# A change to a kernel

A Trainium2 kernel in raw Bass. Each change is traced through the code before it is run; then its result is given, and at the end why.

## The inputs

From the reference program:

~~~python
D_MODEL = 1024
BATCH = 1
SEQ = 256
DEPTH = 2
HEAD_DIM = 64
ROPE_THETA = 10000.0
RMS_EPS = 1e-6
QBLK = 128
NEG_INF = -1e30
GRID_W = 64
NA_HEADS = 8
NA_ROWS = 8
NA_COLS = 16
NA_WIDTH = NA_HEADS * HEAD_DIM
MLA_HEADS = 8
MLA_Q_RANK = 256
MLA_KV_RANK = 128
MLA_NOPE = 64
MLA_ROPE = 32
MLA_V = 64
DIL_PAIRS = ((128, 1), (512, 4), (2048, 16))
DIL_GROUPS = len(DIL_PAIRS)
DIL_HEADS = D_MODEL // HEAD_DIM
D_FF = 4 * D_MODEL
N_EVEN = (DEPTH + 1) // 2
N_ODD = DEPTH // 2
EVEN_IN = 3 * NA_WIDTH + MLA_Q_RANK + MLA_KV_RANK + MLA_ROPE
EVEN_MIX = NA_WIDTH + MLA_HEADS * MLA_V
ODD_IN = DIL_GROUPS * 3 * DIL_HEADS * HEAD_DIM
ODD_MIX = DIL_HEADS * HEAD_DIM
N_A = DEPTH // 2
N_B = DEPTH - N_A
MEM_LEN = 256
MEM_HEADS = 4
MEM_HEAD_DIM = D_MODEL // 8
MEM_WIDTH = MEM_HEADS * MEM_HEAD_DIM
CONV_DIM = D_MODEL
CONV_WIDTH = 3
FOX_HEADS = 8
FOX_HEAD_DIM = D_MODEL // FOX_HEADS
FOX_WIDTH = FOX_HEADS * FOX_HEAD_DIM
D_FF_2 = ((8 * D_MODEL // 3 + 255) // 256) * 256
def setup_inputs(seed=0):
    out = dict(first_inputs(seed))
    for name, value in second_inputs(seed + 1).items():
        if name != "x":
            out[name + "_2"] = value
    return out
def setup_inputs(seed=0):
    import zlib
    import numpy as np
    out = dict(_drawn_inputs(seed))
    spreads = {}
    factors = {'ev_q_norm': 3.533,
     'ffn_norm_2': 3.611,
     'mem_norm_2': 8.0,
     'kv_norm_2': 8.0,
     'final_norm_2': 2.714}
    for name, (base, spread) in spreads.items():
        noise = np.random.default_rng([zlib.crc32(name.encode()), seed]).standard_normal(out[name].shape)
        drawn = base * np.exp(spread * noise) if base else spread * noise
        out[name] = __import__('jax').numpy.asarray(drawn.astype(out[name].dtype))
    for name, factor in factors.items():
        out[name] = (out[name] * factor).astype(out[name].dtype)
    return out
~~~

## The kernel

This version passes the check below. Parts that the changes do not touch are left out, as marked.

~~~python
from contextlib import ExitStack
import numpy as np
import concourse.bass as bass
from concourse import mybir
F32 = mybir.dt.float32
F32R = mybir.dt.float32r
ALU = mybir.AluOpType
ACT = mybir.ActivationFunctionType
AXIS = mybir.AxisListType
P = 128
S = 256
TT = S // P
D = 1024
KD = D // P
CH = 2048
TCOLS = CH // KD
EPS = 1e-6
# ... lines 18 to 22 left out
RUN = S // RES
DIL_W = S + 2 * RUN
FF1, FF2 = 4096, 2816
ROWS, GRID = 4, 64
SLOTS = 6
CONST = {}
# ... lines 29 to 34 left out
NCONST = _at
FIRST = CONST["window"][1]
# ... lines 37 to 44 left out
NGAIN = _at
class Count:
    def __init__(self, sem):
        self.sem, self.n, self.dyn = sem, 0, 0
# ... lines 49 to 53 left out
def repeat(engine, n, body, counts=(), straight=False):
# ... lines 55 to 66 left out
class Plan:
    def __init__(self):
        self.stages, self.g, self.u, self.down = [], 0, 0, 0
    def add(self, kind, name, chunks=0, uses=0, **more):
        st = dict(kind=kind, name=name, g=self.g, u=self.u, n=chunks, down=self.down, **more)
# ... lines 72 to 76 left out
def make_plan(w):
# ... lines 78 to 86 left out
    def natural(name, weight, col, blocks, ncols=512, **more):
        p.add("natural", name, 2 * blocks, blocks, w=weight, col=col, blocks=blocks,
              ncols=ncols, **more)
    def down(name, weight, rows, ncols=D, ks=2, after="x", src="h", **more):
# ... lines 91 to 152 left out
def build_program(nc, a, out):
# ... lines 154 to 171 left out
    with ctx:
        def sb(name, shape, dt=F32):
            return ctx.enter_context(nc.sbuf_tensor(name, shape, dt))
        def sem(name):
            return ctx.enter_context(nc.semaphore(name))
        W_raw = sb("W_raw", [P, 2, CH])
        W_hi = sb("W_hi", [P, 2, CH], F32R)
        W_lo = sb("W_lo", [P, 2, CH], F32R)
        XM = sb("XM", [P, KD, 2, S], F32R)
        XN = sb("XN", [P, KD, 2, S], F32R)
        SX = sb("SX", [P, 2, 2, 2 * S], F32R)
        X = sb("X", [P, TT, D])
        K = sb("K", [P, NCONST])
        G = sb("G", [P, NGAIN])
# ... lines 186 to 188 left out
        ST = sb("ST", [P, 64])
        RR = sb("RR", [P, S])
        U = sb("U", [P, 23040])
        PS = ctx.enter_context(nc.psum_tensor("PS", [P, 8, 512], F32))
# ... lines 193 to 195 left out
        const = lambda name: K[:, CONST[name][0]:CONST[name][1]]
# ... lines 197 to 201 left out
        R = dict(na_qk=2048, na_v=4096, mla_qn=5120, mla_kn=6656, latent=8192, lat_s=9024,
# ... lines 203 to 212 left out
        RB = dict(mem_k0=8192, mem_k1=9216, mem_v0=10240, mem_v1=11264, fox_k=12288,
# ... lines 214 to 217 left out
        RB["mem_q0"], RB["mem_q1"] = RB["fox_q"], RB["mem_k0"]
        T3 = region(RB["sm"], 512)
        GF = region(RB["pt"], D)
        conv_b = region(RB["fox_k"], 1024).rearrange("p (c n) -> p c n", c=2)
        conv_cu = region(RB["fox_k"] + 1024, 2 * (S + 2)).rearrange("p (f t) -> p f t", f=2)
# ... lines 223 to 231 stand in the diff
        raw_tail = sem("raw_tail")
        raw_full = [sem("raw_full0"), sem("raw_full1")]
        w_hi = sem("w_hi")
        w_lo = sem("w_lo")
        chunk_done = sem("chunk_done")
# ... lines 237 to 241 left out
        x_new = sem("x_new")
        n_sq = sem("n_sq")
        n_rstd = sem("n_rstd")
# ... lines 245 to 251 left out
        n_lo = sem("n_lo")
# ... lines 253 to 281 left out
        out_done = sem("out_done")
        def head(what, h):
# ... lines 284 to 297 left out
            if what == "dil":
                pb, blk, pair = 64 * (h % 2), h // 8, h // 2
# ... lines 300 to 320 left out
        x_count = 0
        for st in stages:
# ... lines 323 to 367 left out
                last_norm = st
            st["norm"] = last_norm
            st["n_rows"], st["n_factors"], st["sum0"] = n_rows, n_factors, n_sums
            if st["kind"] == "conv" or st.get("post") == "copy":
# ... lines 372 to 378 stand in the diff
            after["led"] = st["lone"]
            after["raised"] = (st["kind"] == "norm" and st["rows"] and not st["twice"]
                               and st is not stages[0]) or st["kind"] == "fill" or after.get("latents", False)
        last_score, last_pt = {}, {}
        for n, e in enumerate(heads):
            u, i = e["unit"], e["slot"]
            free, taken = e["free"], e["taken"]
            e["o_bank"] = taken if e["G"] == 3 else taken + u % 2
# ... lines 387 to 425 left out
        for n, st in enumerate(stages):
# ... lines 427 to 469 left out
        def after_first(engine, n, body, first=1):
# ... lines 471 to 477 left out
        def _(sp):
            for t in range(TT):
                sp.dma_start(X[:, t, :], a["x"][0, t * P:(t + 1) * P, :]).then_inc(x_in[t], 16)
            def load(g, slot, src, ks, n):
# ... lines 482 to 488 stand in the diff
                    half = NA_H * SLOTS * GRID // 2
                    cols = slice((g - 3) * half, (g - 2) * half)
                    sp.dma_start(region(R["na_bias"] + cols.start, half), a["na_bias"][:, cols]
                                 ).then_inc(bias_in[g - 3], 16)
            for st in stages:
# ... lines 494 to 496 left out
                if st["name"] == "norm_mlp0":
                    sp.dma_start(K[:, FIRST:], a["const"][:, FIRST:]).then_inc(consts_in, 16)
# ... lines 499 to 534 left out
                elif kind == "forget":
                    load(g0, slots[0], w_[:, :, st["col"]:st["col"] + 8], KD, 8)
                elif kind == "down":
                    ks = st["ks"]
                    def body(i):
                        for s in range(2):
                            load(g0 + 2 * i + s, slots[s],
                                 w_[:, bass.ds((2 * i + s) * ks, ks), :], ks, st["ncols"])
                    repeat(sp, n // 2, body)
# ... lines 544 to 553 stand in the diff
            def chunk_ready(g, h=1):
                pe.wait_ge(w_lo, 2 * g + h + 1)
            def acc_free(u):
                if not isinstance(u, int) or u >= 2:
                    pe.wait_ge(acc_read, u - 1)
            def wT(tile, slot, k, fb):
                return tile[:, slot, k * TCOLS + fb * P:k * TCOLS + (fb + 1) * P]
            both_halves = lambda xn, k: xn[:, k, :, :].rearrange("p a t -> p (a t)")
            def up_chunk(g, u, slot, pair, xn=XN, first=True, between=None,
# ... lines 563 to 566 left out
                steps = [(fb, k) for fb in range(2) for k in range(KD)]
                for fb, k in sorted(steps, key=lambda x: x[1]) if by_k else steps:
# ... lines 569 to 573 left out
                    if fb == 0 and first and xn is XN and k % 2 == 0:
                        pe.wait_ge(n_lo, xn_ready + k // 2 + 1)
# ... lines 576 to 580 left out
                    else:
                        mm(bank[:, S:], wT(W_lo, slot, k, fb), xn[:, k, 0, :],
                           start=False, stop=False)
                        last = mm(bank, wT(W_hi, slot, k, fb), both, start=False,
                                  stop=k == KD - 1)
                last.then_inc(chunk_done, 1)
            def three(bank, xh, xl, wh, wl, start, stop):
# ... lines 588 to 606 stand in the diff
                if st["fill"]["what"] == "k":
                    up_chunk(g, u, g % 2, u % 2, XM, between=between, at=(0, 3))
                    return
                chunk_ready(g)
                acc_free(u)
                pe.wait_ge(xm_done, 4)
                for t in range(TT):
                    for k in range(KD):
# ... lines 615 to 621 left out
            def down_chunk(st, g, staged, slot, first, final, tiles=range(TT), last_half=True):
                pe.wait_ge(st_lo, staged)
                ncols, ks_n = st["ncols"], st["ks"]
                by_half = (ncols, ks_n) == (D, 2)
                chunk_ready(g, 0 if by_half or ks_n * ncols <= CH // 2 else 1)
                for t in tiles:
                    steps = [(ks, b) for ks in range(ks_n) for b in range(2)]
# ... lines 629 to 652 left out
            def turn(st):
                for b in range(4):
                    if st["x0"]:
                        pe.wait_ge(x_new, st["x0"] - (1 if b < 2 else 0))
                    elif b == 0:
                        pe.wait_ge(x_in[0], 16)
                        pe.wait_ge(x_in[1], 16)
                    turn_rows(X, b)
            def spread(st):
                pe.wait_ge(n_rstd, 2 * st["norm"]["i"] + (4 if st["norm"]["twice"] else 2))
                pe.wait_ge(n_lo, xn_ready + 4)
# ... lines 664 to 728 left out
            def open_attention(st):
# ... lines 730 to 732 left out
                if st["name"] == "even":
                    pe.wait_ge(x_new, uq["x0"] + 4)
# ... lines 735 to 751 left out
                                  region(src + t * 768 + h * 96, 96), ident)
                last.then_inc(mla_t, 1)
            pe.wait_ge(warm, 1)
            def idle_work(n):
                for _ in range(n):
# ... lines 757 to 763 stand in the diff
                if kind == "norm":
                    if st["fill"] and not st["again"]:
                        fill_chunk(st, lambda: turn(st))
                    else:
                        if st["x0"] and not st["fill"]:
                            acc_free(u0)
                            for _ in range(3):
                                mm(PS[:, 2 * pairs[0], :], XN[:, 0, 0, 0:P], both_halves(XN, 0),
# ... lines 772 to 778 stand in the diff
                elif kind == "fill":
                    fill_chunk(st)
                elif kind == "mem_turn":
                    turn_memory(st["blocks"])
                elif kind in ("up", "glu"):
                    def body(i, ss=(0, 1)):
                        for s in ss:
                            opens = s == 1 and st.get("next_attend")
                            between, at = opens and (lambda: open_attention(opens)), (0, 4)
                            if st["raised"] and starts(i, s - 1 if n > 1 else 0):
                                between, at = (lambda: spread(st)), (1, 0)
                            if s == 1 and sums_in(st, i):
                                between, at = turn_sums, (1, 0)
                            up_chunk(g0 + 2 * i + s, u0 + 2 * i + s, slots[s], pairs[s],
                                     first=s == 0 and (starts(i) or not st["raised"]),
                                     between=between, at=at, by_k=st["led"] and starts(i, s))
# ... lines 795 to 798 left out
                elif kind == "conv":
                    for c in range(n):
                        up_chunk(g0 + c, u0 + c, (g0 + c) % 2, (u0 + c) % 2, first=c == 0,
                                 between=(lambda: spread(st)) if c == 1 else None, at=(1, 0))
                elif kind == "natural":
                    for b in range(st["blocks"]):
# ... lines 805 to 811 left out
                        for c in range(2):
                            opens = c == 0 and st.get("next_attend")
                            between = {1: lambda: open_attention(opens)} if opens else {}
                            if st["dest"] == "na_v" and c == 1:
                                between = {1: turn_queries}
# ... lines 817 to 823 stand in the diff
                        if q >= 2:
                            pe.wait_ge(rope_kept, 4 * i + b - 1)
                        for pr in range(4):
                            for t in range(TT):
# ... lines 828 to 832 left out
                    def body(i, opens=None):
                        for b in range(6):
                            acc_free(u0 + 6 * i + b)
                            for c in range(2):
                                between = {}
                                if opens and (b, c) == (5, 0):
                                    between = {1: lambda: open_attention(opens)}
                                if opens and (b, c) == (5, 1):
                                    between = {t: (lambda u: lambda: scores(u))(opens["units"][1 + t])
                                               for t in range(TT)}
                                if starts(i) and (b, c) == (0, 1):
                                    between = {1: lambda: spread(st)}
# ... lines 845 to 861 left out
                elif kind == "down":
# ... lines 863 to 872 left out
                    if n == 1:
                        if st["name"] == "uq":
                            pe.wait_ge(x_new, st["x0"])
# ... lines 876 to 975 left out
        def _(act):
            A = nc.scalar.activation
            def split_hi(g, slot, hs=(0, 1)):
                if not isinstance(g, int) or g >= 2:
                    act.wait_ge(chunk_done, g - 1)
                act.wait_ge(raw_full[slot], raw_count(g, slot))
                for h in hs:
                    A(W_hi[:, slot, halves(h)], W_raw[:, slot, halves(h)],
                      ACT.Copy).then_inc(w_hi, 1)
            def ahead(g, slot):
                if not isinstance(g, int) or g + 1 < G_TOTAL:
                    split_hi(g + 1, 1 - slot)
            def cross(g, u, pair, times=1.0):
                act.wait_ge(chunk_done, g + 1)
                if not isinstance(u, int) or u >= 2:
# ... lines 991 to 1003 stand in the diff
                    if st["i"] + again:
                        act.wait_ge(n_rstd, 2 * (st["i"] + again))
                    A(junk[:, t, n], src[:, t, n], ACT.Square, scale=D ** -0.5,
                      accum_out=ST[:, 2 * t + b:2 * t + b + 1]).then_inc(n_sq, 1)
            def keep_rows(st):
                act.wait_ge(r_rows, st["n_rows"])
                A(RR[:], PS[:, 4, 0:S], ACT.Copy, scale=st["norm"]["times"]).then_inc(r_kept, 1)
            def round_xs(st, dst, bank, blocks):
                for b in blocks:
                    act.wait_ge(n_tr, 4 * st["turn"] + b + 1)
                    for k in (2 * b, 2 * b + 1):
                        last = A(tokens_out(st, dst[:, k, 0, :]),
                                 tokens_in(st, PS[:, bank + b, (k % 2) * S:(k % 2 + 1) * S]),
                                 ACT.Copy, scale=G[:, st["gain"] + k:st["gain"] + k + 1])
                    last.then_inc(n_hi, 1)
# ... lines 1019 to 1021 left out
            def stage_hi(st, j, g, slot, early=False):
# ... lines 1023 to 1037 left out
                A(SX[:, slot, 0, 0:st["ks"] * S], down_src(st, j), ACT.Copy).then_inc(st_hi, 1)
            def exps(n):
                e = heads[n]
                act.wait_ge(s_soft, n + 1)
                for t in range(TT):
                    src = e["probs"] if e["bias"] else e["scores"]
                    A(e["probs"][:, e["cols"][t]], src[:, e["cols"][t]], ACT.Exp,
                      bias=e["mx"][:, t:t + 1], scale=-1.0 if e["bias"] else e["scale"],
                      accum_out=e["z"][:, t:t + 1]).then_inc(s_exp, 1)
            def keep_pt(n, parts=None):
                e = heads[n]
                for g in range(e["parts"]) if parts is None else parts:
                    act.wait_ge(s_pt, e["group"][g])
                    if e["pt_free"] > 0:
# ... lines 1052 to 1068 stand in the diff
                    if st["fill"]:
# ... lines 1070 to 1079 stand in the diff
                        if g0 == 0:
                            split_hi(1, 1)
                            square(st, 0)
                    if not st["again"]:
                        square(st, 1)
                    if st["lone"] and g0:
                        split_hi(g0 + 1, slots[1], (1,))
# ... lines 1087 to 1097 left out
                elif kind in ("up", "conv", "natural"):
                    def body(i, ss=(0, 1)):
                        for s in ss:
                            if st.get("dest") == "na_v" and s == 1:
                                act.wait_ge(mla_t, 4)
                                A(region(R["mla_qT"], 2048)[0:96, :],
                                  PS[0:96, 4:8, :].rearrange("p b n -> p (b n)"),
                                  ACT.Copy).then_inc(mla_a, 1)
# ... lines 1106 to 1142 left out
                elif kind == "glu":
                    def body(i):
                        for s in range(2):
                            if not (st["led"] and starts(i, s)):
                                ahead(g0 + 2 * i + s, slots[s])
                            if s == 0 and sums_in(st, i):
                                act.wait_ge(f_a, 2)
                                A(f_abs, f_abs, ACT.Ln, bias=1.0).then_inc(f_a, 1)
                            if st.get("sums") and isinstance(i, int) and i + s == 1:
                                A(ST[:, 60 + i:61 + i], G[:, 0:1], ACT.Silu)
                            if s == 1:
# ... lines 1154 to 1157 left out
                                A(T3, T1, ACT.Silu).then_inc(silu_out, 1)
                            cross(g0 + 2 * i + s, u0 + 2 * i + s, pairs[s])
                    if st.get("sums"):
                        act.wait_ge(f_v, 1)
                        A(f_abs, f_abs, ACT.Exp, scale=-1.0).then_inc(f_a, 1)
# ... lines 1163 to 1167 left out
                elif kind == "dilated_in":
                    def keep(i, b):
                        act.wait_ge(rope_tr, 4 * i + b + 1)
                        at = i * DIL_SIZE + (DIL0 + (b // 2) * 2048 + (b % 2) * 1024)
                        A(U[:, bass.ds(at, 1024)],
                          PS[:, 4 + 2 * (b % 2):6 + 2 * (b % 2), :].rearrange("p b n -> p (b n)"),
                          ACT.Copy).then_inc(rope_kept, 1)
# ... lines 1175 to 1231 left out
                elif kind == "attend":
# ... lines 1233 to 1240 left out
                    if st["name"] == "even":
                        keep_unit(us[0])
                        act.wait_ge(chunk_done, g0)
                        A(region(R["na_v"] + 512, 512), PS[:, st["taken"] + 1, :], ACT.Copy,
                          scale=rstd_of(1)).then_inc(v_kept, 1)
# ... lines 1246 to 1254 left out
                    elif st["name"] == "dilated":
                        act.wait_ge(chunk_done, g0)
                        for t in (1, 0):
                            A(region(DIL0 + 2 * DIL_SIZE + 4096 + 1024 + t * 512, 512)[0:RUN, :],
                              PS[RUN:P, st["taken"] + t, :], ACT.Copy,
                              scale=rope_rstd(t)[RUN:P, :]).then_inc(v_kept, 1)
# ... lines 1261 to 1286 left out
        def _(dve):
# ... lines 1288 to 1293 left out
            def split_lo(g, slot, hs=(0, 1)):
                for h in hs:
                    dve.wait_ge(w_hi, 2 * g + h + 1)
                    V.tensor_tensor(W_lo[:, slot, halves(h)], W_raw[:, slot, halves(h)],
                                    W_hi[:, slot, halves(h)], ALU.subtract).then_inc(w_lo, 1)
# ... lines 1299 to 1324 left out
            def soft(n):
# ... lines 1326 to 1331 left out
                if e["bias"] is None and e["scale"] == 1.0:
                    V.tensor_reduce(e["mx"], sc, AXIS.X, ALU.max, negate=True).then_inc(s_soft, 1)
                    return
                if e["bias"] is None:
                    link(V.tensor_reduce(e["mx"], sc, AXIS.X, ALU.max, negate=True))
                    V.tensor_scalar(e["mx"], e["mx"], e["scale"], None,
                                    ALU.mult).then_inc(s_soft, 1)
# ... lines 1339 to 1341 left out
                for t in range(TT):
                    cols = e["cols"][t]
                    if e["bias"] == "na":
                        add = region(R["na_bias"] + (e["h"] * SLOTS + 2 - 2 * t) * GRID, S)
                    elif e["bias"] == "dil":
                        add = const("dil")[:, t * DIL_W:(t + 1) * DIL_W]
                    else:
                        add = region(fox_bias_at[e["h"]] + t * P, cols.stop - cols.start)
# ... lines 1350 to 1375 left out
            def rope32(dst, x, t, h, complete=False):
# ... lines 1377 to 1381 left out
                V.tensor_tensor(m1, x, tab(cos, 0, 32), ALU.mult)
                V.tensor_tensor(m2[:, :, 0:16], x[:, :, 16:32], tab(sin, 0, 16), ALU.mult)
                link(V.tensor_tensor(m2[:, :, 16:32], x[:, :, 0:16], tab(sin, 16, 32), ALU.mult))
                last = V.tensor_tensor(dst, m1, m2, ALU.add)
                last.then_inc(mla_p, 1) if complete else link(last)
            def scale_latents():
# ... lines 1388 to 1393 stand in the diff
                for t in range(TT):
                    V.tensor_scalar(lat_s[:, t * 384:t * 384 + 256], lat[:, t * 416:t * 416 + 256],
                                    ST[:, 4 + t:5 + t], None, ALU.mult)
                    last = V.tensor_scalar(lat_s[:, t * 384 + 256:t * 384 + 384],
                                           lat[:, t * 416 + 256:t * 416 + 384],
                                           ST[:, 6 + t:7 + t], None, ALU.mult)
                last.then_inc(mla_p, 1)
            def fox_mask(part):
                dve.wait_ge(ck_in, 32)
                for t, hs in (((0, range(6)), (0, range(6, 8))), ((1, range(3)),), ((1, range(3, 6)),),
# ... lines 1404 to 1409 left out
                    mask = const("causal")[:, t * S:t * S + n_keys].unsqueeze(1)
                    last = V.tensor_tensor(dst, mask.to_broadcast([P, len(hs), n_keys]), ck, ALU.subtract)
                last.then_inc(fox_masked, 1)
            def window_bias(hs):
                dve.wait_ge(bias_in[hs[0] // 4], 16)
                rows = len(hs) * SLOTS
                view = region(R["na_bias"] + hs[0] * SLOTS * GRID, rows * GRID).rearrange(
# ... lines 1417 to 1422 stand in the diff
                    for b in range(2):
# ... lines 1424 to 1430 stand in the diff
                if st["raised"]:
                    rows_at = st["n_rows"]
                if kind == "mem_rows":
                    for t in range(TT):
                        dve.wait_ge(n_rstd, 2 * mem_i + t + 1)
                        V.tensor_scalar(MEM_S[:, t, :], MEM[:, t, :], ST[:, 2 * t:2 * t + 1], None,
                                        ALU.mult).then_inc(n_scaled, 1)
                elif kind == "mem_scale":
# ... lines 1439 to 1453 stand in the diff
                        ahead(g0, slots[0])
                        for b in range(4) if kind == "norm" else ():
                            rest_xs(st, XN, 4 + b, b).then_inc(n_lo, 1)
                    if st.get("twice"):
                        dve.wait_ge(gain_in, 16)
                        dve.wait_ge(n_tr, 4 * st["turn"] + 4)
                        scale_x(st, rstd_of)
# ... lines 1461 to 1475 left out
                elif kind == "up":
# ... lines 1477 to 1479 left out
                    def body(i, ss=(0, 1)):
                        for s in ss:
# ... lines 1482 to 1495 left out
                            else:
                                if starts(i, s):
                                    dve.wait_ge(n_sq, 4 * (st["norm"]["i"] + 1))
# ... lines 1499 to 1501 left out
                                V.scalar_tensor_tensor(dst, T1, 0.0, T1, ALU.max,
                                                       ALU.mult).then_inc(h_done, 1)
# ... lines 1504 to 1507 left out
                elif kind == "glu":
                    def body(i):
# ... lines 1510 to 1522 left out
                        V.tensor_tensor(T1.rearrange("p (f t) -> p f t", f=2),
                                        T1.rearrange("p (f t) -> p f t", f=2),
                                        RR[:].unsqueeze(1).to_broadcast([P, 2, S]),
                                        ALU.mult).then_inc(gate_scaled, 1)
# ... lines 1527 to 1532 left out
                        if sums_in(st, i):
                            dve.wait_ge(f_turn, 1)
                            V.tensor_copy(ST[:, 32:48], PS[:, 4, 0:16]).then_inc(f_col, 1)
                        dve.wait_ge(acc_read, u0 + 2 * i + 2)
                        dve.wait_ge(silu_out, st["silu0"] + i + 1)
                        V.tensor_tensor(U[:, bass.ds(H0 + i * 512, 512)], T3, T2,
                                        ALU.mult).then_inc(h_done, 1)
                    after_first(dve, n // 2, body, 6 if st.get("sums") else 1)
                elif kind == "natural":
                    ncols = st["ncols"]
                    for b in range(st["blocks"]):
# ... lines 1544 to 1553 left out
                        dve.wait_ge(n_rstd, 2 * st["norm"]["i"] + 2)
# ... lines 1555 to 1661 left out
                elif kind == "down":
# ... lines 1663 to 1675 left out
                    for t in range(TT):
                        y = PS[:, 4 + 2 * t:6 + 2 * t, :].rearrange("p b n -> p (b n)")
                        if st["after"] == "x":
                            for b in range(2):
# ... lines 1680 to 1688 left out
                                V.scalar_tensor_tensor(X[:, t, h], y[:, h],
                                                       factor_of(t) if st.get("factor") else 1.0,
                                                       X[:, t, h], ALU.mult, ALU.add).then_inc(x_new, 1)
                            continue
                        if st["after"] == "kv":
# ... lines 1694 to 1700 left out
                            V.tensor_copy(region(R["mla_v"] + t * 512, 512)
                                          .rearrange("p (h d) -> p h d", h=8),
                                          yh[:, :, 64:128]).then_inc(x_new, 2)
                    if st["after"] == "q":
                        for t in range(TT):
                            dve.wait_ge(x_new, st["x0"] + 2 * t + 2)
# ... lines 1707 to 1714 left out
                elif kind == "mla_turn":
                    dve.wait_ge(mla_t, 1)
                    for b in range(3):
                        col = GAINS["q_norm"] + b if b < 2 else GAINS["ckv_norm"]
                        V.tensor_scalar(region(R["c"] + b * S, S),
                                        PS[:, 4 + b // 2, (b % 2) * S:(b % 2 + 1) * S],
                                        G[:, col:col + 1], None, ALU.mult).then_inc(h_done, 1)
# ... lines 1722 to 1724 left out
                elif kind == "forget":
# ... lines 1726 to 1728 left out
                    V.tensor_tensor(f_z, PS[0:8, 2 * pairs[0], 0:S], f_cum, ALU.add).then_inc(acc_read, 1)
# ... lines 1730 to 1733 left out
                    V.scalar_tensor_tensor(f_abs, f_z, -1.0, f_z, ALU.mult, ALU.max).then_inc(f_v, 1)
# ... lines 1735 to 1790 left out
        def _(pool):
            chain = Count(pool_chain)
            nc.gpsimd.memset(W_raw[:, :, 4 * 416:], 0.0).then_inc(raw_tail, 1)
            chain.inc(nc.gpsimd.memset(ST[:, 62:64], -0.5))
            gains = (a["norm_final"], a["final_norm_2"])
            wide = lambda v: v.rearrange("(o n) -> o n", o=1).to_broadcast([P, D])
            def rstd(cols, width, done):
                chain.inc(nc.gpsimd.tensor_scalar(cols, cols, 1.0 / width, EPS, ALU.mult, ALU.add))
                power(cols, done)
            def power(cols, done, out=None):
# ... lines 1801 to 1807 stand in the diff
            for st in stages:
                g0, n, kind = st["g"], st["n"], st["kind"]
                def mean(i, t):
                    pool.wait_ge(n_sq, 4 * i + 2 * t + 2)
# ... lines 1812 to 1821 stand in the diff
                        power(ST[:, 2 * t:2 * t + 1], n_rstd, rstd_of(t))
                    done = 2 * st["i"] + 2
                    if st["twice"]:
                        for t in range(TT):
                            mean(st["i"] + 1, t)
                            pool.wait_ge(pool_chain, chain.value())
                            chain.inc(nc.gpsimd.tensor_tensor(ST[:, 2 * t:2 * t + 1], ST[:, 2 * t:2 * t + 1],
                                                              ST[:, 62:63], ALU.pow))
                            pool.wait_ge(pool_chain, chain.value())
                            nc.gpsimd.tensor_tensor(rstd_of(t), rstd_of(t), ST[:, 2 * t:2 * t + 1],
                                                    ALU.mult).then_inc(n_rstd, 1)
                        done += 2
                    if st["factor"]:
                        pool.wait_ge(n_rstd, done)
# ... lines 1836 to 1845 left out
                if kind == "down":
                    def body(i, js=(0, 1)):
                        for s in js:
                            j, slot = 2 * i + s, (g0 + s) % 2
                            pool.wait_ge(st_hi, st["staged0"] + j + 1)
                            nc.gpsimd.tensor_tensor(SX[:, slot, 1, 0:st["ks"] * S], down_src(st, j),
                                                    SX[:, slot, 0, 0:st["ks"] * S],
                                                    ALU.subtract).then_inc(st_lo, 1)
# ... lines 1854 to 1860 left out
                    if st["name"] == "ev_o":
                        pool.wait_ge(x_new, st["x0"] + 4)
                        pool.dma_start(MEM, a["mem_2"][0].rearrange("(t p) n -> p t n", p=P)
                                       ).then_inc(mem_in, 16)
                    if st["name"] in ("od_o", "b_out"):
                        pool.wait_ge(x_new, st["x0"] + 4)
                        pool.dma_start(GF, wide(gains[st["name"] == "b_out"])).then_inc(gain_in, 16)
# ... lines 1868 to 1881 left out
                elif kind == "conv":
# ... lines 1883 to 1889 left out
                    for c in range(4):
                        if c == 3:
                            for j in range(2):
                                slot = (then["g"] + j) % 2
# ... lines 1894 to 1897 left out
                        Pg.tensor_tensor(conv_cu[:, :, 2:S + 2], T2v[0], T2v[1],
                                         ALU.mult).then_inc(conv_cu_done, 1)
# ... lines 1900 to 1909 left out
                        Pg.tensor_tensor(region(H0 + c * 512, 512),
                                         conv_acc.rearrange("p f t -> p (f t)"),
                                         conv_b[:, c % 2, :], ALU.mult).then_inc(conv_done, 1)
                        pool.wait_ge(conv_done, c + 1)
                elif kind == "dilated_in":
                    def body(i):
                        for b in range(4):
# ... lines 1917 to 1919 left out
                            nc.gpsimd.tensor_tensor(rope_out[:, b % 2, :], rope_m1, rope_m2,
                                                    ALU.add).then_inc(rope_sum, 1)
# ... lines 1922 to 1960 left out
def kernel(**inputs):
# ... lines 1962 to 1965 left out
    gains = np.concatenate(
# ... lines 1967 to 1988 left out
~~~

## The check

Each version is built for the chip and then run in the instruction-level simulator with its race detector on. The run must end, and the outputs must be finite and agree with the reference within bounds. A version can fail by a data race, a semaphore race, a deadlock, NaN or inf, wrong values, a read of memory that it has not written, or a refusal by the build. The simulator fills memory that was never written with NaN and refuses most reads of bytes that still belong to an earlier tile.

## Change 1, to the kernel above

~~~diff
--- before.py
+++ after.py
@@ -223,9 +223,12 @@
         conv_acc = region(RB["fox_k"] + 1664, 512).rearrange("p (f t) -> p f t", f=2)
         conv_tap = region(RB["fox_k"] + 2176, 512).rearrange("p (f t) -> p f t", f=2)
         dest_at = dict(R, **{k: RB[k] for k in RB if k not in ("sm", "pt")}, h=H0)
+        ident_in = sem("ident_in")
+        gains_in = sem("gains_in")
         first_in = sem("first_in")
         consts_in = sem("consts_in")
         gain_in = sem("gain_in")
+        gain_x, last_half, n_mean = sem("gain_x"), sem("last_half"), sem("n_mean")
         x_in = [sem("x_in0"), sem("x_in1")]
         mem_in = sem("mem_in")
         warm = sem("warm")
@@ -372,7 +375,7 @@
                 n_sums += st["n"]
             st["x0"] = x_count
             if st["kind"] in ("down", "final") or st.get("twice"):
-                x_count += 4
+                x_count += 3 if st["kind"] == "final" else 4
         stages[0]["led"] = stages[0]["raised"] = False
         for st, after in zip(stages, stages[1:]):
             st["lone"] = st["kind"] == "norm" and not st["fill"]
@@ -482,7 +485,7 @@
                 if not isinstance(g, int) or g >= 2:
                     sp.wait_ge(w_lo, 2 * (g - 1))
                 elif g == 1:
-                    sp.wait_ge(raw_full[0], 16)
+                    sp.wait_ge(x_in[1], 16)
                 dst = W_raw[:, slot, 0:ks * n].rearrange("p (k n) -> p k n", k=ks)
                 sp.dma_start(dst, src).then_inc(raw_full[slot], 16)
                 if isinstance(g, int) and g in (3, 4):
@@ -544,10 +547,11 @@
                     if n % 2:
                         load(g0 + n - 1, (g0 + n - 1) % 2, w_[:, (n - 1) * ks:n * ks, :], ks,
                              st["ncols"])
-            for t in range(TT):
-                sp.wait_ge(x_new, x_count - 4 + 2 * (t + 1))
-                sp.dma_start(out[0, t * P:(t + 1) * P, :], X[:, t, :]).then_inc(out_done, 16)
-            sp.wait_ge(out_done, 16 * TT)
+            for i, (t, b) in enumerate(((0, 0), (1, 0), (1, 1))):
+                sp.wait_ge(x_new, x_count - 3 + i)
+                sp.dma_start(out[0, t * P:(t + 1) * P, b * 512:(b + 1) * 512],
+                             X[:, t, b * 512:(b + 1) * 512]).then_inc(out_done, 16)
+            sp.wait_ge(out_done, 16 * 4)
         @block.tensor
         def _(pe):
             mm, tr = nc.tensor.matmul, nc.tensor.transpose
@@ -588,19 +592,19 @@
                 mm(bank, xh, wh, start=start, stop=False)
                 mm(bank, xh, wl, start=False, stop=False)
                 return mm(bank, xl, wh, start=False, stop=stop)
-            def natural_chunk(g, slot, pair, c, ncols, between={}):
-                for t in range(TT):
-                    if t in between:
+            def natural_chunk(g, slot, pair, c, ncols, between={}, by_half=False):
+                steps = [(t, ks) for t in range(TT) for ks in range(4)]
+                for t, ks in sorted(steps, key=lambda x: x[1] // 2) if by_half else steps:
+                    if ks == 0 and t in between:
                         between[t]()
-                    for ks in range(4):
-                        k, n = 4 * c + ks, slice(ks * ncols, (ks + 1) * ncols)
-                        if t == 0 and ks in (0, 2):
-                            chunk_ready(g, ks // 2)
-                        if t == 0 and k % 2 == 0:
-                            pe.wait_ge(n_lo, xn_ready + k // 2 + 1)
-                        last = three(PS[:, 2 * pair + t, 0:ncols],
-                                     XN[:, k, 0, t * P:(t + 1) * P], XN[:, k, 1, t * P:(t + 1) * P],
-                                     W_hi[:, slot, n], W_lo[:, slot, n], k == 0, k == KD - 1)
+                    k, n = 4 * c + ks, slice(ks * ncols, (ks + 1) * ncols)
+                    if t == 0 and ks in (0, 2):
+                        chunk_ready(g, ks // 2)
+                    if t == 0 and k % 2 == 0:
+                        pe.wait_ge(n_lo, xn_ready + k // 2 + 1)
+                    last = three(PS[:, 2 * pair + t, 0:ncols],
+                                 XN[:, k, 0, t * P:(t + 1) * P], XN[:, k, 1, t * P:(t + 1) * P],
+                                 W_hi[:, slot, n], W_lo[:, slot, n], k == 0, k == KD - 1)
                 last.then_inc(chunk_done, 1)
             def fill_chunk(st, between=None):
                 g, u = st["g"], st["u"]
@@ -757,7 +761,7 @@
                     mm(PS[:, 0, :], T[:, 0:P], T[:, 0:512], start=True, stop=True)
             idle_work(3)
             staged = 0
-            pe.wait_ge(first_in, 32)
+            pe.wait_ge(ident_in, 16)
             for st in stages:
                 g0, u0, n, kind = st["g"], st["u"], st["n"], st["kind"]
                 slots, pairs = (g0 % 2, (g0 + 1) % 2), (u0 % 2, (u0 + 1) % 2)
@@ -772,7 +776,7 @@
                                    start=True, stop=True)
                         turn(st)
                         if g0 == 0:
-                            idle_work(3)
+                            idle_work(2)
                         if st["fill"]:
                             fill_chunk(st)
                     xn_ready = 4 * st["k"]
@@ -817,7 +821,7 @@
                             if st["raised"] and (b, c) == (0, 1):
                                 between = {1: lambda: spread(st)}
                             natural_chunk(g0 + 2 * b + c, slots[c], (u0 + b) % 2, c, st["ncols"],
-                                          between)
+                                          between, by_half=g0 + c == 0)
                 elif kind == "dilated_in":
                     def turn_rope(i, b, q):
                         pe.wait_ge(rope_sum, 4 * i + b + 1)
@@ -991,13 +995,13 @@
                     act.wait_ge(acc_read, u - 1)
                 A(T0[:, pair, :].rearrange("p (f t) -> p f t", f=2),
                   PS[:, 2 * pair:2 * pair + 2, S:2 * S], ACT.Copy, scale=times).then_inc(cross_out, 1)
-            def square(st, t, again=0):
+            def square(st, t, again=0, start=0, upto=2):
                 if st["kind"] == "mem_scale":
                     act.wait_ge(mem_in, 16)
                 elif st["x0"] == 0:
                     act.wait_ge(x_in[t], 16)
                 src, junk = (MEM, MEM_S) if st["kind"] == "mem_scale" else (X, XS)
-                for b in range(2):
+                for b in range(start, upto):
                     n = slice(b * 512, b * 512 + 512)
                     if st["kind"] != "mem_scale" and st["x0"]:
                         act.wait_ge(x_new, st["x0"] + 4 * again - 3 + 2 * t + b)
@@ -1052,17 +1056,25 @@
                         act.wait_ge(s_pv, e["pt_free"])
                     dst, src = (e["ptile"][0], e["pt"][0]) if g == 0 else e["narrow"]
                     A(dst, src, ACT.Copy).then_inc(s_pte, 1)
-            act.dma_start(K[:, 0:FIRST], a["const"][:, 0:FIRST]).then_inc(first_in, 16)
-            act.dma_start(G[:], a["gains"]).then_inc(first_in, 16)
+            act.dma_start(K[:, 0:P], a["const"][:, 0:P]).then_inc(ident_in, 16)
+            act.dma_start(G[:], a["gains"]).then_inc(gains_in, 16)
             act.wait_ge(warm, 1)
             A(ST[:, 60:61], T[:, 0:1], ACT.Square)
-            act.wait_ge(first_in, 32)
+            act.wait_ge(x_in[1], 16)
+            act.dma_start(K[:, P:FIRST], a["const"][:, P:FIRST]).then_inc(first_in, 16)
+            act.wait_ge(gains_in, 16)
             for st in stages:
                 g0, u0, n, kind = st["g"], st["u"], st["n"], st["kind"]
                 slots, pairs = (g0 % 2, (g0 + 1) % 2), (u0 % 2, (u0 + 1) % 2)
                 if kind == "final":
-                    for t in range(TT):
-                        square(st, t)
+                    square(st, 0)
+                    square(st, 1, upto=1)
+                    act.wait_ge(gain_x, 1)
+                    act.wait_ge(n_rstd, 2 * st["i"] + 1)
+                    A(X[:, 0, 512:], X[:, 0, 512:], ACT.Copy, scale=ST[:, 0:1]).then_inc(last_half, 1)
+                    act.wait_ge(last_half, 1)
+                    act.dma_start(out[0, 0:P, 512:], X[:, 0, 512:]).then_inc(out_done, 16)
+                    square(st, 1, start=1)
                 elif kind == "norm":
                     if g0 and not st["again"]:
                         square(st, 0)
@@ -1070,10 +1082,13 @@
                         ahead(g0, slots[0])
                         round_xs(st, XN, 4, range(4))
                     else:
-                        round_xs(st, XN, 4, (0, 1))
+                        round_xs(st, XN, 4, (0,))
                         if g0 == 0:
                             act.wait_ge(raw_tail, 1)
-                            split_hi(0, 0)
+                            split_hi(0, 0, (0,))
+                        round_xs(st, XN, 4, (1,))
+                        if g0 == 0:
+                            split_hi(0, 0, (1,))
                         else:
                             split_hi(g0 + 1, slots[1], (0,))
                         round_xs(st, XN, 4, (2, 3))
@@ -1388,6 +1403,7 @@
                 lat = region(R["latent"], 832)
                 lat_s = region(R["lat_s"], 768)
                 dve.wait_ge(mla_r, 2)
+                dve.wait_ge(first_in, 16)
                 for t in range(TT):
                     rope32(KPE[:, t * 32:(t + 1) * 32].unsqueeze(1),
                            lat[:, t * 416 + 384:t * 416 + 416].unsqueeze(1), t, 1)
@@ -1417,6 +1433,11 @@
                     "p (r n) -> p r n", r=rows)
                 V.tensor_tensor(view, view, const("window").unsqueeze(1).to_broadcast([P, rows, GRID]),
                                 ALU.add).then_inc(bias_ready, 1)
+            def final_scale(st, t, b):
+                dve.wait_ge(n_rstd, 2 * st["i"] + t + 1)
+                h = slice(b * 512, b * 512 + 512)
+                V.scalar_tensor_tensor(X[:, t, h], X[:, t, h], ST[:, 2 * t:2 * t + 1], GF[:, h],
+                                       ALU.mult, ALU.mult).then_inc(x_new, 1)
             def scale_x(st, rstd):
                 for t in range(TT):
                     dve.wait_ge(n_rstd, 2 * st["i"] + t + 1)
@@ -1424,7 +1445,7 @@
                         h = slice(b * 512, b * 512 + 512)
                         V.scalar_tensor_tensor(X[:, t, h], X[:, t, h], rstd(t), GF[:, h],
                                                ALU.mult, ALU.mult).then_inc(x_new, 1)
-            dve.wait_ge(first_in, 32)
+            dve.wait_ge(gains_in, 16)
             for st in stages:
                 g0, u0, n, kind = st["g"], st["u"], st["n"], st["kind"]
                 slots, pairs = (g0 % 2, (g0 + 1) % 2), (u0 % 2, (u0 + 1) % 2)
@@ -1439,15 +1460,20 @@
                     mem_i = st["i"]
                 elif kind == "final":
                     dve.wait_ge(gain_in, 32)
-                    scale_x(st, lambda t: ST[:, 2 * t:2 * t + 1])
+                    final_scale(st, 0, 0)
+                    dve.wait_ge(n_sq, 4 * st["i"] + 4)
+                    V.tensor_scalar(ST[:, 2:3], ST[:, 2:3], ST[:, 3:4], EPS, ALU.add, ALU.add
+                                    ).then_inc(n_mean, 1)
+                    final_scale(st, 1, 0)
+                    final_scale(st, 1, 1)
                 elif kind in ("norm", "fill"):
                     if kind == "norm" and st["lone"]:
                         for b in range(4):
                             rest_xs(st, XN, 4 + b, b).then_inc(n_lo, 1)
                             if b % 2 and g0:
                                 split_lo(g0 + 1, slots[1], (b // 2,))
-                            elif b == 1:
-                                split_lo(0, 0)
+                            elif b < 2 and not g0:
+                                split_lo(0, 0, (b,))
                             elif b == 3:
                                 split_lo(1, 1)
                     else:
@@ -1801,7 +1827,7 @@
                 pool.wait_ge(pool_chain, chain.value())
                 return nc.gpsimd.tensor_tensor(cols if out is None else out, cols,
                                                ST[:, 62:62 + cols.shape[1]], ALU.pow).then_inc(done, 1)
-            pool.wait_ge(first_in, 32)
+            pool.wait_ge(gains_in, 16)
             both = slice(GAINS["ffn00"], GAINS["ffn00"] + KD)
             nc.gpsimd.tensor_tensor(G[:, both], G[:, both], G[:, GAINS["final"]:GAINS["final"] + KD],
                                     ALU.mult)
@@ -1812,10 +1838,17 @@
                     chain.inc(nc.gpsimd.tensor_scalar(ST[:, 2 * t:2 * t + 1], ST[:, 2 * t:2 * t + 1],
                                                       ST[:, 2 * t + 1:2 * t + 2], EPS,
                                                       ALU.add, ALU.add))
-                if kind in ("final", "mem_scale"):
-                    for t in range(TT) if kind == "final" else (st["t"],):
-                        mean(st["i"], t)
-                        power(ST[:, 2 * t:2 * t + 1], n_rstd)
+                if kind == "final":
+                    mean(st["i"], 0)
+                    power(ST[:, 0:1], n_rstd)
+                    pool.wait_ge(gain_in, 32)
+                    nc.gpsimd.tensor_tensor(X[:, 0, 512:], X[:, 0, 512:], GF[:, 512:],
+                                            ALU.mult).then_inc(gain_x, 1)
+                    pool.wait_ge(n_mean, 1)
+                    power(ST[:, 2:3], n_rstd)
+                elif kind == "mem_scale":
+                    mean(st["i"], st["t"])
+                    power(ST[:, 2 * st["t"]:2 * st["t"] + 1], n_rstd)
                 elif kind == "norm":
                     for t in range(0 if st["again"] else TT):
                         mean(st["i"], t)
~~~

### Trace

1. The hunks, in order.
 - Semaphores: adds `ident_in`, `gains_in`, `gain_x`, `last_half`, `n_mean`.
 - Counting loop: the final stage adds 3 to `x_count`, not 4.
 - `load`, g == 1: waits `x_in[1]` instead of `raw_full[0]`.
 - SP tail: three half-row DMAs from X, gated on `x_new`; the `out_done` total becomes 64.
 - `natural_chunk`: flattened steps with an optional half-first order, touching PS banks 2*pair+t, W_hi/W_lo and XN.
 - PE start: waits `ident_in`; `idle_work(2)`; `by_half` for chunk 0.
 - `square`: gains `start` and `upto`.
 - ACT start: three DMAs (K[:, 0:P], G, K[:, P:FIRST]). ACT final: scales X[:, 0, 512:] in place and stores it. ACT norm: split_hi(0, 0) by halves.
 - DVE: `first_in` wait moves into `scale_latents`; `final_scale` is new; ST[:, 2:3] mean on DVE; split_lo(0, 0) by halves.
 - Pool: waits `gains_in`; the final stage multiplies X[:, 0, 512:] by GF.

2. Start-up DMAs. `ident_in` and `gains_in` each have one DMA worth 16 and are waited at 16, so each wait means its own data landed. Pool, DVE and ACT wait `gains_in` before G; PE waits `ident_in`. The third DMA, K[:, P:FIRST], raises `first_in`, whose only printed wait is in `scale_latents`. `window_bias` reads `const("window")`, which ends at FIRST, and itself waits only `bias_in`. Is it called after `scale_latents` on DVE? The call sites are left out, as is the CONST layout, so this stays undecided and carries no weight.

3. `load` for g == 1: `sp.wait_ge(x_in[1], 16)`. It writes slot 1 of W_raw, which nothing has used except the Pool memset of `W_raw[:, :, 4 * 416:]`. Whether chunk 1 reaches those columns depends on the first stage's width in left-out lines. The removed wait was for slot 0's load, which does not order that memset either, so the hunk takes away no order with it.

4. `natural_chunk` with `by_half`. The stable sort on ks // 2 gives (0,0), (0,1), (1,0), (1,1), (0,2), (0,3), (1,2), (1,3). `chunk_ready(g, 0)` precedes the first four and `chunk_ready(g, 1)` precedes (0,2), before any second-half read. Start and stop go by k, and t = 0 and t = 1 use banks 2*pair and 2*pair+1. Two interleaved groups in separate banks do not clear each other's bits, since the Trainium skill's PSUM page limits a first matmul's clear to its own bank. The last step is still (1,3), so `chunk_done` rises after all matmuls. `between` still fires once per t at ks == 0. This closes.

5. Halved splits for chunk 0. ACT gives w_hi 1 after `split_hi(0, 0, (0,))` and 2 after `(1,)`. DVE's `split_lo(0, 0, (b,))` for b = 0, 1 waits 2*0+0+1 = 1, then 2. ACT issues round 0, split half 0, round 1, split half 1; DVE needs rounding 0, w_hi 1, rounding 1, w_hi 2. The orders agree, so there is no cycle. At b = 3 `split_lo(1, 1)` still runs, because `b < 2` is false there.

6. Final-stage statistics. ACT runs square(0), then square(1, upto=1), giving `n_sq` 4i+3. Pool's `mean(i, 0)` waits 4i+2, then `power` raises `n_rstd` to 2i+1. Pool multiplies X[:, 0, 512:] by GF after `gain_in` 32; ACT's earlier squares of that region are ordered by `n_sq` 4i+2. ACT then waits `gain_x` and `n_rstd`, scales, waits `last_half`, and stores. Then square(1, start=1) gives 4i+4, DVE adds ST[:, 2:3] + ST[:, 3:4] + EPS and raises `n_mean`, and Pool raises `n_rstd` to 2i+2. Could these three engines wait in a ring? DVE's first need is `n_rstd` 2i+1, which Pool gives without DVE. ACT's needs come from Pool before Pool waits `n_mean`. No ring. All operands are in SBUF, legal for Pool and DVE.

7. `out_done`: SP issues 3 DMAs and ACT 1, 4 × 16 = 64, and the only printed wait is for the full total. Any order of landing meets it only when all have landed. This closes.

8. SP's output waits against the `x_new` count. The loop stores `st["x0"] = x_count` first and then adds 3 for the final stage, so with x0 the final stage's base, the ending `x_count` is x0 + 3. `square` checks the meaning of x0: its waits are x0 - 3 + 2t + b, from x0 - 3 to x0, so x0 is the value after all four increments of the preceding down stage, before any final scaling.
 DVE's final increments are `final_scale(st, 0, 0)` → x0+1, `(1, 0)` → x0+2, `(1, 1)` → x0+3. SP waits `x_count - 3 + i` with `enumerate` starting at 0: i = 0 waits x0, i = 1 waits x0+1, i = 2 waits x0+2.

9. Does another wait on SP make up the missing one? For i = 0 the value x0 is reached when the last down block adds into X. SP then issues the DMA that reads X[:, 0, 0:512]. DVE writes those bytes in `final_scale(st, 0, 0)` only after `n_rstd` 2i+1, which needs ACT's squares and Pool's power. Between `sp.wait_ge(x_new, ...)` and `sp.dma_start` stands nothing else, and `final_scale` waits `n_rstd` but never `out_done`. So the read and the write are unordered both ways. The old form, `x_count - 4 + 2 * (t + 1)`, gave base+2 and base+4, after the scaling writes of each tile; the new one is short by one each time.

10. The other trips. i = 1 stores X[:, 1, 0:512] at x0+1, before the DVE write that raises x0+2. i = 2 stores X[:, 1, 512:] at x0+2, before the write that raises x0+3. All three SP stores are one block early. The ACT store of X[:, 0, 512:] is correctly gated by `last_half`.

11. Ranking. The SP stores reading X while DVE's `final_scale` writes the same halves is certain from the counts; unscaled or partly scaled values would reach the output as a consequence, but the detector sees the unordered accesses first. The `window` read of step 2 is only possible, and would also be a data race. Deadlock and a semaphore race found no support. The forecast is a data race on X between the SP output DMAs and DVE.

Verdict before the run: it fails with a data race (chance of passing: 3 in 100).

### Result

The version failed with a data race.

~~~text
RaceCondition: Single-core race (core 0)
READ(X) without proper synchronization with prior op WRITE(X) which is DVE instruction #1526, but this READ is only synchronized with DVE instructions through #1525. The current op is SDMA packets on HWDGE queue of SP (qSPDynamicHW) engines 0,1,2,3,4,5,6,7,8,9,10,11,12,13,14,15 (#304 on engine 0).
Prior Instruction I-12610 : DVE TensorScalarPtr wait:S[n_rstd]>=25 out=[dt.float32@X_set:[[2048, 128], [1, 512]]] in=[dt.float32@X_set:[[2048, 128], [1, 512]], dt.float32@ST_set:[[64, 128], [1, 1]], dt.float32@U_set+22016:[[23040, 128], [1, 512]]] op0=AluOpType.mult reverse0=False op1=AluOpType.mult reverse1=False apply_transpose=False is_tensor_scalar_addr=False is_scalar_tensor_tensor=True is_tensor_tensor_scan=False negate_second_output=False  update:S[x_new]++1
Current Instruction I-812 :  SP DMACopy wait:S[x_new]>=52 out=[dt.float32@out_x_set:[[1024, 128], [1, 512]]] in=[dt.float32@X_set:[[2048, 128], [1, 512]]] queue=qSPDynamicHW mode=Copy oob_is_err=True cce_op=AluOpType.bypass single_packet=False ant_dge_precooked=True  update:S[out_done]+=16
~~~

## Trying a fix

Steps 8 to 10 found this. DVE #1526, `final_scale(st, 0, 0)`, raises `x_new` from 52 to 53 after `n_rstd` 25; SP I-812 waits only 52. A repair can wait 53, 54, 55: `x_count - 2 + i`, since `x_count` ends at 55.

~~~diff
--- before.py
+++ after.py
@@ -549,5 +549,5 @@
                              st["ncols"])
             for i, (t, b) in enumerate(((0, 0), (1, 0), (1, 1))):
-                sp.wait_ge(x_new, x_count - 3 + i)
+                sp.wait_ge(x_new, x_count - 2 + i)
                 sp.dma_start(out[0, t * P:(t + 1) * P, b * 512:(b + 1) * 512],
                              X[:, t, b * 512:(b + 1) * 512]).then_inc(out_done, 16)
~~~

Each SP store now waits for the `final_scale` write of its own half: base+1, base+2, base+3. The last wait equals the final `x_count`, which DVE reaches without waiting for SP, so no deadlock arises. The ACT store and the `out_done` total of 64 stay. The remaining risk is a fault hidden behind this one; the `first_in` question for `window_bias` weighs little, since that stage ran before the reported race. Chance of passing: 93 in 100.

The patched version passed the check.

The run confirms that the counts 53, 54 and 55 end the reported race. It does not test any hunk alone, and the patched version was not run on a chip. The patch cures the fault: each SP store waits for the scaling of its own half, and nothing of the change is given up. The forecast's "that stage ran before the reported race" guesses at the left-out call sites of `window_bias`.

## Why change 1 failed

A store must be ordered after the write that produces its data, here by waiting for at least the count that this write raises; the rule comes from the code and the message. Before the change, SP stored a whole tile only after both of its scaled halves had been counted.

A chip could be harmed too. The Trainium skill says engines synchronize only through semaphores, and nothing else printed holds the DMA back, so it could store unscaled values (not run).

The trace in hindsight. Steps 8 and 9 decided it.

Step 6 has one false phrase: "DVE's first need is `n_rstd` 2i+1". DVE's first wait in the final stage is `dve.wait_ge(gain_in, 32)`, and `n_rstd` 2i+1 follows it. The finding that there is no ring is unaffected. On step 1's "`by_half` for chunk 0": `by_half=g0 + c == 0` does not name b, so it would hold for the first chunk of every block of a stage whose g0 is 0; step 4's argument covers each such chunk.

Step 2 left its question open because the call sites are left out. Step 3 left open only whether chunk 1 reaches the memset columns, and its finding does not need that. The patched version has both the delayed `first_in` wait and the changed `load` wait, and the simulator found no fault in either; on a chip that is not run.

To carry over. When a stage's semaphore total changes or its consumer is split into finer waits, compute the base and check that each wait reaches at least the count raised by the write it needs, unless something else orders the two. Put in the first value of the loop index, here 0.
